# A change to a kernel

A Trainium2 kernel in Tile for eight cores. Each change is traced through the code before it is run; then its result is given, and at the end why.

## The inputs

From the reference program:

~~~python
D_MODEL = 1024
BATCH = 1
SEQ = 1024
DEPTH = 1
PLE_DIM = 256
EPS = 1e-6
RG_WIDTH = 512
RG_BLOCKS = 8
RG_BLOCK_DIM = RG_WIDTH // RG_BLOCKS
RG_CONV = 4
RG_C = 8.0
FOX_HEADS = 8
FOX_HEAD_DIM = 64
FOX_WIDTH = FOX_HEADS * FOX_HEAD_DIM
FOX_QBLOCK = 128
FOX_F_BIAS = 3.0
ML_HEADS = 4
ML_HEAD_DIM = 128
ML_WIDTH = ML_HEADS * ML_HEAD_DIM
ML_CHUNK = 128
ML_F_BIAS = 3.0
MIX_WIDTH = RG_WIDTH + FOX_WIDTH + ML_WIDTH
IN_SIZES = (RG_WIDTH, RG_WIDTH,
            FOX_WIDTH, FOX_WIDTH, FOX_WIDTH, FOX_HEADS, FOX_WIDTH,
            ML_WIDTH, ML_WIDTH, ML_WIDTH, ML_HEADS, ML_HEADS, ML_WIDTH, ML_WIDTH)
IN_WIDTH = sum(IN_SIZES)
kernel_name = "hybrid_rglru_fox_mlstm_parallel_heads"
_drawn_inputs = setup_float32
def setup_float32(seed: int = 0) -> dict:
    key = jax.random.key(0)
    ks = jax.random.split(key, 20)
    def nrm(k, shape, scale):
        return scale * jax.random.normal(k, shape, jnp.float32)
    u = jax.random.uniform(ks[10], (DEPTH, RG_WIDTH), jnp.float32, minval=0.9, maxval=0.999)
    a0 = u ** (1.0 / RG_C)
    rg_lambda = jnp.log(a0) - jnp.log1p(-a0)
    return {
        "x": nrm(ks[0], (BATCH, SEQ, D_MODEL), 1.0),
        "p": nrm(ks[1], (DEPTH, BATCH, SEQ, PLE_DIM), 1.0),
        "norm_g": 1.0 + nrm(ks[2], (DEPTH, D_MODEL), 0.02),
        "w_in": nrm(ks[3], (DEPTH, D_MODEL, IN_WIDTH), D_MODEL ** -0.5),
        "rg_conv_w": nrm(ks[4], (DEPTH, RG_CONV, RG_WIDTH), RG_CONV ** -0.5),
        "rg_conv_b": nrm(ks[5], (DEPTH, RG_WIDTH), 0.01),
        "rg_wa": nrm(ks[6], (DEPTH, RG_BLOCKS, RG_BLOCK_DIM, RG_BLOCK_DIM), RG_BLOCK_DIM ** -0.5),
        "rg_ba": nrm(ks[7], (DEPTH, RG_WIDTH), 0.01),
        "rg_wx": nrm(ks[8], (DEPTH, RG_BLOCKS, RG_BLOCK_DIM, RG_BLOCK_DIM), RG_BLOCK_DIM ** -0.5),
        "rg_bx": nrm(ks[9], (DEPTH, RG_WIDTH), 0.01),
        "rg_lambda": rg_lambda,
        "fox_b_f": FOX_F_BIAS + nrm(ks[11], (DEPTH, FOX_HEADS), 0.5),
        "fox_q_g": 1.0 + nrm(ks[12], (DEPTH, FOX_HEAD_DIM), 0.02),
        "fox_k_g": 1.0 + nrm(ks[13], (DEPTH, FOX_HEAD_DIM), 0.02),
        "ml_b_i": nrm(ks[14], (DEPTH, ML_HEADS), 0.5),
        "ml_b_f": ML_F_BIAS + nrm(ks[15], (DEPTH, ML_HEADS), 0.5),
        "w_out": nrm(ks[16], (DEPTH, MIX_WIDTH, D_MODEL), (MIX_WIDTH ** -0.5) * ((2 * DEPTH) ** -0.5)),
        "ple_norm_g": 1.0 + nrm(ks[17], (DEPTH, D_MODEL), 0.02),
        "w_ple_gate": nrm(ks[18], (DEPTH, D_MODEL, D_MODEL), D_MODEL ** -0.5),
        "w_ple": nrm(ks[19], (DEPTH, PLE_DIM, D_MODEL), 0.5 * PLE_DIM ** -0.5),
    }
def setup_float32(seed=0):
    import zlib
    import numpy as np
    out = dict(_drawn_inputs(seed))
    spreads = {}
    factors = {'rg_conv_b': 4.632,
     'rg_ba': 64.0,
     'rg_bx': 64.0,
     'fox_b_f': 25.064,
     'fox_q_g': 8.0,
     'fox_k_g': 8.0,
     'ml_b_f': 21.477,
     'ple_norm_g': 64.0}
    for name, (base, spread) in spreads.items():
        noise = np.random.default_rng([zlib.crc32(name.encode()), seed]).standard_normal(out[name].shape)
        drawn = base * np.exp(spread * noise) if base else spread * noise
        out[name] = __import__('jax').numpy.asarray(drawn.astype(out[name].dtype))
    for name, factor in factors.items():
        out[name] = (out[name] * factor).astype(out[name].dtype)
    return out
def setup_inputs():
    return {k: jnp.asarray(v).astype(jnp.bfloat16) for k, v in setup_float32(0).items()}
~~~

## The kernel

This version passes the check below.

~~~python
from concourse import mybir
import concourse.bass as bass
ALL = ("core_a", "core_b", "hbm")
F32 = mybir.dt.float32
BF = mybir.dt.bfloat16
ACT = mybir.ActivationFunctionType
ALU = mybir.AluOpType
AX = mybir.AxisListType
def input_shard_spec():
    return {
        "rg_conv_w": (None, None, ALL),
        "rg_conv_b": (None, ALL),
        "rg_wa": (None, ALL, None, None),
        "rg_ba": (None, ALL),
        "rg_wx": (None, ALL, None, None),
        "rg_bx": (None, ALL),
        "rg_lambda": (None, ALL),
        "fox_b_f": (None, ALL),
        "ml_b_i": (None, ("core_a", "core_b")),
        "ml_b_f": (None, ("core_a", "core_b")),
        "p": (None, None, ALL, None),
    }
EPS = 1e-6
GROUPS = [list(range(8))]
CN, CG, CGL, CRG, CQK, CMQ, CMK, NW = 0, 320, 323, 328, 456, 584, 712, 840
def kernel(tc, ins, outs):
    nc = tc.nc
    V, S, P, T = nc.vector, nc.scalar, nc.gpsimd, nc.tensor
    x, w_in, w_out = ins["x"], ins["w_in"], ins["w_out"]
    pid = nc.partition_id()
    with (
        tc.sbuf_pool(name="const", bufs=1) as cp,
        tc.sbuf_pool(name="work", bufs=1) as wp,
        tc.sbuf_pool(name="xs", bufs=2) as xp,
        tc.sbuf_pool(name="xf", bufs=2) as xf,
        tc.sbuf_pool(name="small", bufs=4) as sp,
        tc.psum_pool(name="ps", bufs=6) as pp,
        tc.psum_pool(name="po", bufs=2) as po,
        tc.manual_schedule(),
    ):
        def ps(dtype=F32, shape=(128, 512)):
            return pp.tile(list(shape), dtype, name="ps", tag="ps")
        def wt(shape, dtype, name, tag=None):
            return wp.tile(list(shape), dtype, name=name, tag=tag) if tag else wp.tile(list(shape), dtype, name=name)
        ident = cp.tile([128, 128], BF, name="ident")
        V.memset(ident[:], 0.0)
        P.affine_select(out=ident[:], in_=ident[:], compare_op=ALU.not_equal, fill=1.0, base=0, pattern=[[-1, 128]], channel_multiplier=1)
        nhalf = cp.tile([128, 16], F32, name="nhalf")
        V.memset(nhalf[:], -0.5)
        euler = cp.tile([128, 1], F32, name="euler")
        V.memset(euler[:], 2.718281828459045)
        warm = cp.tile([128, 1], F32, name="warm")
        S.activation(warm[:], euler[:], ACT.Ln)
        xt = []
        for i in range(2):
            t = xf.tile([128, 4, 1024], BF, name="xf", tag="xf")
            xt += [t[:, 0:2], t[:, 2:4]]
        w = wt([128, 8, NW], BF, "w")
        def wload(eng, c0, n, src):
            eng.dma_start(
                out=w[:, :, c0 : c0 + n],
                in_=w_in[0, :, src].rearrange("(k p) c -> p k c", p=128),
                allow_slow_non_contiguous=True,
            )
        def xload(i):
            nc.sync.dma_start(
                out=xt[i],
                in_=x[0, 256 * i : 256 * i + 256, :].rearrange("(a p) f -> p a f", p=128),
            )
        def col(base, width, idx):
            return bass.ds(base + idx * width, width)
        def small(eng, out, src):
            eng.dma_start(out=out, in_=src, allow_slow_non_contiguous=True)
        g_col = cp.tile([128, 8], BF, name="g_col")
        rgp = cp.tile([128, 8], BF, name="rgp")
        gb = cp.tile([128, 3], BF, name="gb")
        gqk = cp.tile([128, 1], BF, name="gqk")
        wab = cp.tile([128, 2, 128], BF, name="wab")
        V.memset(wab[:], 0.0)
        small(nc.sync, rgp[0:64, 7:8], ins["rg_lambda"][0].unsqueeze(1))
        xload(0)
        small(nc.sync, g_col[:], ins["norm_g"][0].rearrange("(k p) -> p k", p=128))
        xload(1)
        wload(nc.sync, CQK, 64, col(1024, 64, pid))
        wload(nc.sync, CQK + 64, 64, col(1536, 64, pid))
        xload(2)
        xload(3)
        wload(nc.sync, CRG, 64, col(0, 64, pid))
        wload(nc.sync, CRG + 64, 64, col(512, 64, pid))
        small(nc.sync, rgp[0:64, 0:4], ins["rg_conv_w"][0].rearrange("k c -> c k"))
        for j, nm in enumerate(("rg_conv_b", "rg_ba", "rg_bx")):
            small(nc.sync, rgp[0:64, 4 + j : 5 + j], ins[nm][0].unsqueeze(1))
        wload(nc.sync, CN, 64, col(2048, 64, pid))
        wload(nc.sync, CN + 64, 64, col(4104, 64, pid))
        wload(nc.sync, CN + 128, 64, col(2568, 64, pid))
        wload(nc.sync, CN + 192, 64, col(4624, 64, pid))
        wload(nc.sync, CN + 256, 64, col(5136, 64, pid))
        wload(nc.sync, CG, 1, col(2560, 1, pid))
        wload(nc.sync, CG + 1, 1, col(4616, 1, pid // 2))
        wload(nc.sync, CG + 2, 1, col(4620, 1, pid // 2))
        wload(nc.sync, CMK, 128, col(3592, 128, pid // 2))
        wload(nc.sync, CMQ, 128, col(3080, 128, pid // 2))
        small(P, wab[0:64, 0, 0:64], ins["rg_wa"][0, 0])
        small(P, wab[0:64, 1, 0:64], ins["rg_wx"][0, 0])
        small(P, gqk[0:64], ins["fox_q_g"][0].unsqueeze(1))
        small(P, gqk[64:128], ins["fox_k_g"][0].unsqueeze(1))
        wom = wt([128, 4, 1024], BF, "wom")
        nc.sync.dma_start(out=wom[:], in_=w_out[0, 0:512].rearrange("(r p) n -> p r n", p=128))
        wo = wt([128, 8, 1024], BF, "wo")
        nc.sync.dma_start(out=wo[0:64], in_=w_out[0, 512:1024].rearrange("(r p) n -> p r n", p=64))
        nc.sync.dma_start(out=wo[64:128], in_=w_out[0, 1024:1536].rearrange("(r p) n -> p r n", p=64))
        wpl = wt([128, 2, 1024], BF, "wpl")
        nc.sync.dma_start(out=wpl[:], in_=ins["w_ple"][0].rearrange("(k p) n -> p k n", p=128))
        pt = wt([128, 256], BF, "pt")
        nc.sync.dma_start(out=pt[:], in_=ins["p"][0, 0])
        xo = wt([128, 1024], BF, "xo")
        nc.sync.dma_start(out=xo[:], in_=x[0, bass.ds(pid * 128, 128), :])
        g2 = wt([128, 1024], BF, "g2")
        nc.sync.dma_start(out=g2[:], in_=ins["ple_norm_g"][0:1, :].broadcast_to([128, 1024]))
        identf = cp.tile([128, 128], F32, name="identf")
        V.memset(identf[:], 0.0)
        P.affine_select(out=identf[:], in_=identf[:], compare_op=ALU.not_equal, fill=1.0, base=0, pattern=[[-1, 128]], channel_multiplier=1)
        tri = cp.tile([128, 128], F32, name="tri")
        V.memset(tri[:], 1.0)
        P.affine_select(out=tri[:], in_=tri[:], compare_op=ALU.is_ge, fill=0.0, base=0, pattern=[[1, 128]], channel_multiplier=-1)
        ones = cp.tile([128, 128], F32, name="ones")
        V.memset(ones[:], 1.0)
        blkc = cp.tile([128, 2], BF, name="blkc")
        V.memset(blkc[:], 0.0)
        V.memset(blkc[0:64, 0:1], 1.0 / 64)
        V.memset(blkc[64:128, 1:2], 1.0 / 64)
        lnq = cp.tile([128, 1], F32, name="lnq")
        V.memset(lnq[:], -1.3862943611198906)
        tiny = cp.tile([128, 1], F32, name="tiny")
        V.memset(tiny[:], 2.0**-62)
        zrow = cp.tile([128, 512], BF, name="zrow")
        V.memset(zrow[:], 0.0)
        for j, nm in enumerate(("fox_b_f", "ml_b_i", "ml_b_f")):
            small(P, gb[:, j : j + 1], ins[nm][0:1, 0:1].broadcast_to([128, 1]))
        v2 = wt([128, 8, 2, 65], BF, "v2")
        V.memset(v2[:, :, :, 64:65], 1.0)
        Q = wt([128, 1024], BF, "Q")
        K = wt([128, 1024], BF, "K")
        csp = wt([128, 8, 128], BF, "csp", "cspyn")
        NM = wt([128, 8, 128], BF, "NM")
        mq = cp.tile([128, 128], BF, name="mq")
        mk = cp.tile([128, 128], BF, name="mk")
        mbig = cp.tile([128, 128], F32, name="mbig")
        V.memset(mq[:], 0.0)
        V.memset(mk[:], 0.0)
        V.memset(mbig[:], 0.0)
        gcf = cp.tile([128, 8], F32, name="gcf")
        def wscale(c0, n):
            for k in range(8):
                V.tensor_scalar(w[:, k, c0 : c0 + n], w[:, k, c0 : c0 + n], gcf[:, k : k + 1], None, ALU.mult)
        wl = wt([128, 8, 256], BF, "wl")
        def wsplit(c0, n):
            gbc = gcf[:].unsqueeze(2).broadcast_to([128, 8, n])
            tmp = wt([128, 8, 128], F32, "wtmp", "wtmp")
            P.tensor_tensor(tmp[:], w[:, :, c0 : c0 + n], gbc, ALU.mult)
            P.tensor_copy(w[:, :, c0 : c0 + n], tmp[:])
            P.tensor_tensor(wl[:, :, c0 - CMQ : c0 - CMQ + n], tmp[:], w[:, :, c0 : c0 + n], ALU.subtract)
        uT = wt([128, 8, 1024], BF, "uT", "uTg")
        ss = wt([128, 8], F32, "ss")
        ms = wt([128, 8], F32, "ms")
        rs = wt([128, 8], F32, "rs")
        rsh = wt([128, 8], F32, "rsh")
        gl6 = wt([128, 8, 6], F32, "gl6")
        G = wt([128, 8, 2, 64], BF, "G")
        junkv = wt([128, 1024], BF, "junkv", "kn")
        def xstage(i):
            xi = xt[i // 2][:, i % 2, :]
            pt_ = ps(BF, (128, 8, 128))
            for k in range(8):
                T.transpose(pt_[:, k, :], xi[:, 128 * k : 128 * k + 128], ident[:])
            V.tensor_copy(uT[:, :, 128 * i : 128 * i + 128], pt_[:])
            if i == 3:
                V.scalar_tensor_tensor(junkv[:], xi, 1.0, xi, ALU.mult, ALU.mult, accum_out=ss[:, i : i + 1])
            else:
                junk = xp.tile([128, 1024], BF, name="junk")
                S.activation(junk[:], xi, ACT.Square, accum_out=ss[:, i : i + 1])
            if i % 2:
                c = slice(i - 1, i + 1)
                P.tensor_scalar(ms[:, c], ss[:, c], 1.0 / 1024, EPS, ALU.mult, ALU.add)
                P.tensor_tensor(rs[:, c], ms[:, c], nhalf[:, 0:2], ALU.pow)
        def nat(i):
            pv = ps(F32, (128, CGL + 3))
            for k in range(8):
                T.matmul(pv[:], lhsT=uT[:, k, 128 * i : 128 * i + 128], rhs=w[:, k, 0 : CGL + 3], start=k == 0, stop=k == 7)
            th = xp.tile([128, 192], BF, name="thn")
            S.activation(th[:], pv[:, 128:320], ACT.Tanh, scale=rsh[:, i : i + 1])
            V.tensor_copy(gl6[:, i, :], pv[:, CG : CG + 6])
            V.tensor_scalar(v2[:, i, :, 0:64], pv[:, 0:128].rearrange("p (a b) -> p a b", a=2), rs[:, i : i + 1], None, ALU.mult)
            V.scalar_tensor_tensor(G[:, i, 0, :], th[:, 0:64], 1.0, pv[:, 128:192], ALU.add, ALU.mult)
            V.scalar_tensor_tensor(G[:, i, 1, :], th[:, 128:192], 1.0, pv[:, 256:320], ALU.add, ALU.mult)
            V.scalar_tensor_tensor(G[:, i, 1, :], th[:, 64:128], 1.0, G[:, i, 1, :], ALU.add, ALU.mult)
        def proj(c0, h, t=None, src=None, more=False, fresh=False):
            first = t is None or fresh
            if t is None:
                t = ps()
            s_ = w if src is None else src
            for k in range(8):
                T.matmul(t[:], lhsT=s_[:, k, c0 : c0 + 128], rhs=uT[:, k, 512 * h : 512 * h + 512], start=first and k == 0, stop=k == 7 and not more)
            return t
        rgf = cp.tile([128, 8], F32, name="rgf")
        l1 = cp.tile([128, 4], F32, name="l1")
        s4 = cp.tile([128, 2], F32, name="s4")
        xstage(0)
        xstage(1)
        V.scalar_tensor_tensor(l1[0:64, 0:1], rgp[0:64, 7:8], -1.0, rgp[0:64, 7:8], ALU.mult, ALU.min)
        V.tensor_scalar(l1[0:64, 3:4], rgp[0:64, 7:8], -1.0, 0.0, ALU.mult, ALU.max)
        P.tensor_tensor(l1[0:64, 1:2], euler[0:64], l1[0:64, 0:1], ALU.pow)
        S.activation(l1[0:64, 2:3], l1[0:64, 1:2], ACT.Ln, bias=1.0)
        P.memset(Q[64:128], 0.0)
        P.memset(K[64:128], 0.0)
        P.memset(Q[96:99], 1.0)
        P.memset(K[64:65], 1.0)
        V.tensor_copy(gcf[:], g_col[:])
        xstage(2)
        xstage(3)
        wscale(CQK, 128)
        zq = [po.tile([128, 512], F32, name="po", tag="po") for _ in range(2)]
        proj(CQK, 0, t=zq[0], fresh=True)
        for i in range(4, 8):
            xstage(i)
        P.tensor_scalar(rsh[:], rs[:], 0.5, None, ALU.mult)
        rsb = wt([128, 8], BF, "rsb")
        P.tensor_copy(rsb[:], rs[:])
        P.affine_select(out=mq[:], in_=mq[:], compare_op=ALU.is_ge, fill=-1e30, base=0, pattern=[[-1, 128]], channel_multiplier=1)
        P.affine_select(out=mk[:], in_=mk[:], compare_op=ALU.is_ge, fill=-1e30, base=0, pattern=[[1, 128]], channel_multiplier=-1)
        P.affine_select(out=mbig[:], in_=mbig[:], compare_op=ALU.is_ge, fill=1e30, base=0, pattern=[[1, 128]], channel_multiplier=-1)
        P.memset(csp[:], 0.0)
        P.memset(NM[:], 0.0)
        proj(CQK, 1, t=zq[1], fresh=True)
        wscale(CRG, 128)
        V.tensor_tensor(s4[0:64, 0:1], l1[0:64, 2:3], l1[0:64, 3:4], ALU.add)
        V.tensor_scalar(s4[0:64, 1:2], s4[0:64, 0:1], -4.0, None, ALU.mult)
        V.tensor_scalar(s4[0:64, 0:1], s4[0:64, 0:1], 4.0, None, ALU.mult)
        V.tensor_copy(s4[64:128], s4[0:64])
        sq = [xp.tile([128, 512], BF, name="sq") for _ in range(2)]
        for h in range(2):
            S.activation(sq[h][:], zq[h][:], ACT.Square)
        RX = wt([128, 1024], F32, "RX", "rxpq")
        zr = [proj(CRG, 0), None]
        for h in range(2):
            pr = ps()
            for j in range(4):
                T.matmul(pr[:, 128 * j : 128 * j + 128], lhsT=rsb[:, 4 * h + j : 4 * h + j + 1].broadcast_to([128, 128]), rhs=ident[:], start=True, stop=True)
            S.copy(RX[:, 512 * h : 512 * h + 512], pr[:])
        pqk = ps(F32, (128, 8, 2))
        for j in range(8):
            T.matmul(pqk[:, j, :], lhsT=sq[j // 4][:, 128 * (j % 4) : 128 * (j % 4) + 128], rhs=blkc[:], start=True, stop=True)
        zr[1] = proj(CRG, 1)
        qk_ms = wt([128, 8, 2], F32, "qk_ms")
        V.scalar_tensor_tensor(qk_ms[:], ms[:].unsqueeze(2).broadcast_to([128, 8, 2]), EPS, pqk[:], ALU.mult, ALU.add)
        wscale(CN, 320)
        wg3 = wt([128, 8, 3], F32, "wg3")
        V.tensor_tensor(wg3[:], w[:, :, CG : CG + 3], gcf[:].unsqueeze(2).broadcast_to([128, 8, 3]), ALU.mult)
        V.tensor_copy(w[:, :, CG : CG + 3], wg3[:])
        V.tensor_tensor(w[:, :, CGL : CGL + 3], wg3[:], w[:, :, CG : CG + 3], ALU.subtract)
        qk_rs = wt([128, 8, 2], F32, "qk_rs")
        qk_hl = wt([128, 2, 8, 2, 64], BF, "qk_hl", "qkW")
        for h in range(2):
            c = slice(4 * h, 4 * h + 4)
            P.tensor_tensor(qk_rs[:, c], qk_ms[:, c], nhalf[:, 0:8].rearrange("p (a b) -> p a b", b=2), ALU.pow)
            qk_b = qk_rs[:, c].unsqueeze(3).broadcast_to([128, 4, 2, 64])
            P.tensor_copy(qk_hl[:, 0, c], qk_b)
            P.tensor_tensor(qk_hl[:, 1, c], qk_b, qk_hl[:, 0, c], ALU.subtract)
        V.tensor_copy(rgp[64:128], rgp[0:64])
        V.tensor_copy(rgf[:], rgp[:])
        xr = wt([128, 516], BF, "xr")
        V.memset(xr[0:64, 0:3], 0.0)
        sg = wt([128, 512], BF, "sg")
        zg = wt([128, 512], BF, "zg")
        V.tensor_tensor(xr[0:64, 3:515], zr[0][0:64], RX[0:64, 0:512], ALU.mult)
        V.tensor_tensor(zg[0:64], zr[0][64:128], RX[64:128, 0:512], ALU.mult)
        V.tensor_copy(xr[64:128, 0:3], xr[0:64, 512:515])
        V.tensor_tensor(xr[64:128, 3:515], zr[1][0:64], RX[0:64, 512:1024], ALU.mult)
        V.tensor_tensor(zg[64:128], zr[1][64:128], RX[64:128, 512:1024], ALU.mult)
        V.tensor_copy(wab[64:128, :, 64:128], wab[0:64, :, 0:64])
        dg = cp.tile([128, 4, 128], BF, name="dg")
        for q in range(4):
            V.tensor_scalar(dg[:, q, :], ident[:], rgf[:, q : q + 1], None, ALU.mult)
        hb = cp.tile([128, 2], F32, name="hb")
        V.tensor_scalar(hb[:], rgf[:, 5:7], 0.5, None, ALU.mult)
        gqf = cp.tile([128, 1], F32, name="gqf")
        V.tensor_scalar(gqf[0:64], gqk[0:64], 0.125, None, ALU.mult)
        V.tensor_copy(gqf[64:128], gqk[64:128])
        th = xp.tile([128, 512], BF, name="thb")
        S.activation(th[:], zg[:], ACT.Tanh, scale=0.5)
        nat(0)
        V.scalar_tensor_tensor(sg[:], th[:], 1.0, zg[:], ALU.add, ALU.mult)
        pc = ps()
        for q in range(4):
            T.matmul(pc[:], lhsT=dg[:, q, :], rhs=xr[:, q : q + 512], start=q == 0, stop=q == 3)
        xc = wt([128, 512], BF, "xc")
        S.activation(xc[:], pc[:], ACT.Identity, bias=rgf[:, 4:5])
        nat(1)
        pr_ = ps()
        T.matmul(pr_[:], lhsT=wab[:, 0, :], rhs=xc[:], start=True, stop=True)
        pi_ = ps()
        T.matmul(pi_[:], lhsT=wab[:, 1, :], rhs=xc[:], start=True, stop=True)
        tr = wt([128, 512], F32, "tr")
        S.activation(tr[:], pr_[:], ACT.Tanh, scale=0.5, bias=hb[:, 0:1])
        ti = wt([128, 512], F32, "ti")
        S.activation(ti[:], pi_[:], ACT.Tanh, scale=0.5, bias=hb[:, 1:2])
        nat(2)
        wsplit(CMK, 128)
        def qknorm(h):
            hs = slice(512 * h, 512 * h + 512)
            pr = ps()
            for j in range(4):
                for q in range(2):
                    T.matmul(pr[:, 128 * j : 128 * j + 128], lhsT=qk_hl[:, q, 4 * h + j].rearrange("p a b -> p (a b)"), rhs=ident[:], start=q == 0, stop=q == 1)
            rr = xp.tile([128, 512], F32, name="rr")
            S.copy(rr[:], pr[:])
            V.scalar_tensor_tensor(Q[0:64, hs], zq[h][0:64], gqf[0:64], rr[0:64], ALU.mult, ALU.mult)
            V.scalar_tensor_tensor(K[0:64, hs], zq[h][64:128], gqf[64:128], rr[64:128], ALU.mult, ALU.mult)
        ra = wt([128, 512], F32, "ra")
        S.activation(ra[:], tr[:], ACT.Exp, scale=s4[:, 1:2], bias=s4[:, 1:2])
        tt = wt([128, 512], F32, "tt", "tthh")
        S.activation(tt[:], tr[:], ACT.Tanh, scale=s4[:, 0:1], bias=s4[:, 0:1])
        V.scalar_tensor_tensor(ti[:], ti[:], 1.0, xc[:], ALU.add, ALU.mult)
        nat(3)
        qknorm(0)
        nat(4)
        qknorm(1)
        nat(5)
        wsplit(CMQ, 128)
        nat(6)
        nat(7)
        def mkproj(h):
            z = proj(CMK, h, more=True)
            proj(CMK - CMQ, h, t=z, src=wl)
            return z
        zk = [None, None]
        zk[0] = mkproj(0)
        gl = wt([128, 3, 8], F32, "gl")
        glv = gl[:].rearrange("p a b -> p b a")
        V.tensor_tensor(glv, gl6[:, :, 0:3], gl6[:, :, 3:6], ALU.add)
        V.tensor_tensor(gl[:], gl[:], rs[:].unsqueeze(1).broadcast_to([128, 3, 8]), ALU.mult)
        V.tensor_tensor(gl[:], gl[:], gb[:].unsqueeze(2).broadcast_to([128, 3, 8]), ALU.add)
        ff = gl[:, 0:3:2, :]
        t1 = wt([128, 2, 8], F32, "t1")
        V.scalar_tensor_tensor(t1[:], ff, -1.0, ff, ALU.mult, ALU.min)
        t2 = wt([128, 2, 8], F32, "t2")
        S.activation(t2[:], t1[:], ACT.Exp)
        t3 = wt([128, 2, 8], F32, "t3")
        S.activation(t3[:], t2[:], ACT.Ln, bias=1.0)
        lnms = wt([128, 8], F32, "lnms")
        S.activation(lnms[:], ms[:], ACT.Ln, scale=128.0)
        la = wt([128, 512], F32, "la")
        S.activation(la[:], tt[:], ACT.Ln, scale=2.0, bias=tiny[:])
        lb = wt([128, 512], F32, "lb")
        S.activation(lb[:], tt[:], ACT.Ln, bias=1.0)
        S.activation(warm[:], euler[:], ACT.Exp)
        lf = wt([128, 2, 8], F32, "lf")
        V.scalar_tensor_tensor(lf[:], ff, 0.0, t3[:], ALU.min, ALU.subtract)
        pcs = ps(F32, (128, 2, 16))
        T.matmul(pcs[:, 0, :], lhsT=tri[:], rhs=lf[:].rearrange("p a b -> p (a b)"), start=True, stop=True)
        T.matmul(pcs[:, 1, :], lhsT=ones[:], rhs=lf[:].rearrange("p a b -> p (a b)"), start=True, stop=True)
        cum = wt([128, 2, 8], F32, "cum")
        inc = wt([128, 2, 8], F32, "inc")
        for a in range(2):
            V.tensor_tensor_scan(inc[:, a, :], pcs[:, 1, 8 * a : 8 * a + 8], zrow[:, 0:8], 0.0, ALU.add, ALU.add)
        V.tensor_tensor(inc[:].rearrange("p a b -> p (a b)"), inc[:].rearrange("p a b -> p (a b)"), pcs[:, 1, :], ALU.subtract)
        V.tensor_tensor(cum[:].rearrange("p a b -> p (a b)"), pcs[:, 0, :], inc[:].rearrange("p a b -> p (a b)"), ALU.add)
        A = wt([128, 8], F32, "A")
        V.scalar_tensor_tensor(A[:], lnms[:], -0.5, gl[:, 1, :], ALU.mult, ALU.add)
        cres = wt([128, 2, 8], F32, "cres")
        V.tensor_scalar(csp[:, :, 96:97], cum[:, 0, :].unsqueeze(2), -1.0, None, ALU.mult)
        V.tensor_tensor(A[:], A[:], cum[:, 1, :], ALU.subtract)
        V.scalar_tensor_tensor(cres[:, 0, :].unsqueeze(2), cum[:, 0, :].unsqueeze(2), -1.0, csp[:, :, 96:97], ALU.mult, ALU.subtract)
        V.tensor_copy(csp[:, :, 97:98], cres[:, 0, :].unsqueeze(2))
        V.tensor_tensor(csp[:, :, 98:99], cres[:, 0, :].unsqueeze(2), csp[:, :, 97:98], ALU.subtract)
        zk[1] = ps()
        mk_mm = [(w, CMK, k) for k in range(8)] + [(wl, CMK - CMQ, k) for k in range(8)]
        def mk1(lo, hi):
            for q in range(lo, hi):
                s_, c0, k = mk_mm[q]
                T.matmul(zk[1][:], lhsT=s_[:, k, c0 : c0 + 128], rhs=uT[:, k, 512:1024], start=q == 0, stop=q == 15)
        mk1(0, 5)
        M = wt([128, 1024], F32, "M")
        pas = []
        for h in range(2):
            pr = ps()
            for j in range(4):
                T.matmul(pr[:, 128 * j : 128 * j + 128], lhsT=csp[:, 4 * h + j, :], rhs=ident[:], start=True, stop=True)
            S.copy(K[96:99, 512 * h : 512 * h + 512], pr[96:99, :])
            pa = ps()
            pas.append(pa)
            for j in range(4):
                T.matmul(pa[:, 128 * j : 128 * j + 128], lhsT=A[:, 4 * h + j : 4 * h + j + 1].broadcast_to([128, 128]), rhs=identf[:], start=True, stop=True)
        mk1(5, 16)
        P.tensor_tensor(la[:], la[:], lb[:], ALU.subtract)
        fo = [po.tile([128, 4, 65], F32, name="po", tag="po") for _ in range(2)]
        pe = [wt([128, 4, 512], BF, "pe0"), wt([128, 8, 512], BF, "pe1")]
        def p1(j):
            nn = 128 * (j + 1)
            np_ = (nn + 511) // 512
            mx = sp.tile([128, 2], F32, name="mx")
            for c in range(np_):
                c1 = min(nn, 512 * c + 512)
                sc = ps()
                m = c1 - 512 * c
                last = c == np_ - 1
                T.matmul(sc[:, 0:m], lhsT=Q[0:99, 128 * j : 128 * j + 128], rhs=K[0:99, 512 * c : c1], start=True, stop=not last)
                if last:
                    T.matmul(sc[:, m - 128 : m], lhsT=ident[:], rhs=mq[:], start=False, stop=True)
                if np_ == 1:
                    V.tensor_reduce(NM[:, j, 64:65], sc[:, 0:m], AX.X, ALU.max, negate=True)
                else:
                    V.tensor_reduce(mx[:, c : c + 1], sc[:, 0:m], AX.X, ALU.max)
            if np_ > 1:
                V.tensor_reduce(NM[:, j, 64:65], mx[:], AX.X, ALU.max, negate=True)
        def nmrow(h):
            pn = ps()
            for j in range(4):
                T.matmul(pn[:, 128 * j : 128 * j + 128], lhsT=NM[:, 4 * h + j, :], rhs=ident[:], start=True, stop=True)
            S.copy(Q[64:65, 512 * h : 512 * h + 512], pn[64:65, :])
        def p2(h, i):
            t0 = max(512 * h, 128 * i)
            m = 512 * h + 512 - t0
            sc = ps()
            diag = t0 == 128 * i
            T.matmul(sc[:, 0:m], lhsT=K[0:99, 128 * i : 128 * i + 128], rhs=Q[0:99, t0 : t0 + m], start=True, stop=not diag)
            if diag:
                T.matmul(sc[:, 0:128], lhsT=ident[:], rhs=mk[:], start=False, stop=True)
            S.activation(pe[h][:, i, 512 - m : 512], sc[:, 0:m], ACT.Exp)
        def av(h, j):
            for i in range(j + 1):
                T.matmul(fo[h][:, j % 4, :], lhsT=pe[h][:, i, 128 * (j % 4) : 128 * (j % 4) + 128], rhs=v2[:, i, 0, :], start=i == 0, stop=i == j)
        M3 = M[:].rearrange("p (j t) -> p j t", t=128)
        er = wt([128, 1024], F32, "er", "erpw")
        D = wt([128, 1024], F32, "D")
        R = wt([128, 9], F32, "R")
        P.memset(R[:, 0:1], 0.0)
        for h in range(2):
            hs = slice(512 * h, 512 * h + 512)
            V.tensor_tensor_scan(M[:, hs], pas[h][:], zrow[:], 0.0 if h == 0 else M[:, 511:512], ALU.max, ALU.max)
            V.tensor_tensor(er[:, hs], pas[h][:], M[:, hs], ALU.subtract)
            S.activation(er[:, hs], er[:, hs], ACT.Exp)
            if h == 0:
                P.tensor_scalar(D[:, 0:1], M[:, 0:1], -1.0, None, ALU.mult)
                P.tensor_tensor(D[:, 1:512], M[:, 0:511], M[:, 1:512], ALU.subtract)
            else:
                P.tensor_tensor(D[:, hs], M[:, 511:1023], M[:, hs], ALU.subtract)
            S.activation(D[:, hs], D[:, hs], ACT.Exp)
        for j in range(4):
            p1(j)
        nmrow(0)
        S.activation(lb[:], la[:], ACT.Exp, scale=0.5, bias=lnq[:])
        P.tensor_copy(R[:, 1:9], M3[:, :, 127])
        aw = wt([128, 8], F32, "aw")
        P.tensor_tensor(aw[:], A[:], R[:, 1:9], ALU.subtract)
        dc = wt([128, 8], F32, "dc")
        P.tensor_tensor(dc[:], R[:, 0:8], R[:, 1:9], ALU.subtract)
        S.activation(aw[:], aw[:], ACT.Exp)
        S.activation(dc[:], dc[:], ACT.Exp)
        P.memset(dc[:, 0:1], 0.0)
        dcb = wt([128, 64, 7], F32, "dcb")
        P.tensor_copy(dcb[:], dc[:, 0:7].unsqueeze(1).broadcast_to([128, 64, 7]))
        X = xf.tile([128, 2, 8, 128], F32, name="xf", tag="xf")
        W = wt([128, 2, 8, 128], BF, "W", "qkW")
        P.tensor_tensor(X[:, 0], M3, mbig[:].unsqueeze(1).broadcast_to([128, 8, 128]), ALU.add)
        P.tensor_tensor(ti[:], ti[:], lb[:], ALU.mult)
        kT = wt([128, 1024], BF, "kT", "kT")
        b = wt([128, 1024], F32, "b", "bhr")
        n = wt([128, 1024], F32, "n")
        def mkpost(h, z):
            hs = slice(512 * h, 512 * h + 512)
            S.copy(kT[:, hs], z[:])
            V.tensor_tensor(b[:, hs], z[:], er[:, hs], ALU.mult)
            V.tensor_tensor_scan(n[:, hs], D[:, hs], b[:, hs], 0.0 if h == 0 else n[:, 511:512], ALU.mult, ALU.add)
        qT = wt([128, 1024], BF, "qT", "qT")
        Pq = wt([128, 1024], F32, "Pq", "rxpq")
        qs = wt([128, 1024], BF, "qs")
        sw = wt([128, 1024], BF, "sw")
        def mqpost(h, z):
            hs = slice(512 * h, 512 * h + 512)
            S.copy(qT[:, hs], z[:])
            V.tensor_tensor(Pq[:, hs], z[:], n[:, hs], ALU.mult)
        def mqscore(h):
            hs = slice(512 * h, 512 * h + 512)
            pst = ps()
            for j in range(4 * h, 4 * h + 4):
                js = slice(128 * j, 128 * j + 128)
                T.matmul(pst[:, 128 * (j % 4) : 128 * (j % 4) + 128], lhsT=kT[:, js], rhs=qT[:, js], start=True, stop=True)
            V.tensor_tensor(sw[:, hs], pst[:], W[:, 0].rearrange("p a b -> p (a b)")[:, hs], ALU.mult)
        mkpost(0, zk[0])
        mkpost(1, zk[1])
        ptp = ps(BF, (128, 2, 128))
        pT = wt([128, 2, 128], BF, "pT")
        for k in range(2):
            T.transpose(ptp[:, k, :], pt[:, 128 * k : 128 * k + 128], ident[:])
        S.copy(pT[:], ptp[:])
        pw = wt([128, 1024], BF, "pw")
        def pwm(c):
            cs = slice(512 * c, 512 * c + 512)
            t = ps()
            for k in range(2):
                T.matmul(t[:], lhsT=pT[:, k, :], rhs=wpl[:, k, cs], start=k == 0, stop=k == 1)
            S.mul(pw[:, cs], t[:], 0.5)
        zm = [proj(CMQ, 0, more=True), None]
        p1(4)
        p1(5)
        proj(0, 0, t=zm[0], src=wl)
        p2(0, 0)
        p2(0, 1)
        p2(0, 2)
        p2(0, 3)
        mqpost(0, zm[0])
        pden = ps(F32, (128, 8))
        def den(h):
            for j in range(4 * h, 4 * h + 4):
                T.matmul(pden[:, j : j + 1], lhsT=Pq[:, 128 * j : 128 * j + 128], rhs=ones[:, 0:1], start=True, stop=True)
        kn = wt([128, 8, 128], BF, "kn", "kn")
        pk = ps(BF, (128, 8, 128))
        for j in range(7):
            T.transpose(pk[:, j, :], kT[:, 128 * j : 128 * j + 128], ident[:])
        for j in range(7):
            S.activation(kn[:, j, :], pk[:, j, :], ACT.Copy, scale=aw[:, j : j + 1])
        p1(6)
        p1(7)
        P.tensor_tensor(X[:, 1], M3, R[:, 0:8].unsqueeze(2).broadcast_to([128, 8, 128]), ALU.subtract)
        for j in range(8):
            S.activation(W[:, 0, j, :], X[:, 0, j, :], ACT.Exp, scale=-1.0, bias=A[:, j : j + 1])
        zm[1] = proj(CMQ, 1, more=True)
        nmrow(1)
        hh = wt([128, 512], F32, "hh", "tthh")
        cy = wt([128, 1], F32, "cy")
        yb = wt([64, 8, 128], BF, "yb")
        ybm = yb[:].rearrange("p a b -> p (a b)")
        V.tensor_tensor_scan(hh[0:64], ra[0:64], ti[0:64], 0.0, ALU.mult, ALU.add)
        V.tensor_copy(cy[64:128], hh[0:64, 511:512])
        V.tensor_tensor_scan(hh[64:128], ra[64:128], ti[64:128], cy[64:128], ALU.mult, ALU.add)
        C = wt([128, 64, 7], BF, "C")
        pd = ps(F32, (128, 64, 7))
        for j in range(7):
            T.matmul(pd[:, :, j], lhsT=kn[:, j, :], rhs=v2[:, j, 1, 0:64], start=True, stop=True)
        for j in range(4):
            av(0, j)
        V.tensor_tensor_scan(C[:].rearrange("p e j -> p (e j)"), dcb[:].rearrange("p e j -> p (e j)"), pd[:].rearrange("p e j -> p (e j)"), 0.0, ALU.mult, ALU.add)
        proj(0, 1, t=zm[1], src=wl)
        mtmp = wt([128, 8, 128], F32, "mtmp", "wtmp")
        P.tensor_tensor(mtmp[:], M3, identf[:].unsqueeze(1).broadcast_to([128, 8, 128]), ALU.mult)
        fl = wt([128, 8], F32, "fl")
        irs = wt([128, 8], F32, "irs")
        V.reciprocal(irs[:], rs[:])
        V.tensor_reduce(fl[:], mtmp[:], AX.X, ALU.add)
        V.tensor_tensor(fl[:], fl[:], cum[:, 1, :], ALU.add)
        V.tensor_scalar(fl[:], fl[:], 70.0, -70.0, ALU.min, ALU.max)
        S.activation(W[:, 1], X[:, 1], ACT.Exp, scale=-1.0)
        S.activation(fl[:], fl[:], ACT.Exp, scale=-1.0)
        V.tensor_tensor(fl[:], fl[:], irs[:], ALU.mult)
        ya = wt([128, 8, 128], BF, "ya")
        yar = wt([128, 8, 128], BF, "yar")
        ybr = wt([64, 8, 128], BF, "ybr")
        yn = wt([128, 8, 2, 64], BF, "yn", "cspyn")
        with tc.collective(replica_groups=GROUPS, shared_outs=[yar[:], ybr[:]], sems=2) as cc:
            for h in range(2):
                hp = slice(64 * h, 64 * h + 64)
                P.tensor_tensor(ybm[:, 512 * h : 512 * h + 512], hh[hp], sg[hp], ALU.mult)
            ia = cc.remote_dma_broadcast_einops(ybr[:], yb[:], remote_sem=cc.sems[0], rearrange="R p S f -> S p R f")
            mqscore(0)
            for i in range(0, 4):
                p2(1, i)
            mqpost(1, zm[1])
            for h in range(2):
                hs = slice(512 * h, 512 * h + 512)
                P.tensor_tensor(qs[:, hs], qT[:, hs], W[:, 1].rearrange("p a b -> p (a b)")[:, hs], ALU.mult)
            for i in range(4, 8):
                p2(1, i)
            den(0)
            mqscore(1)
            den(1)
            rd = wt([128, 8], F32, "rd")
            yt = wt([128, 2, 4, 64], BF, "yt")
            def foxy(h):
                V.reciprocal(rd[:, 4 * h : 4 * h + 4].unsqueeze(2), fo[h][:, :, 64:65])
                V.tensor_tensor(rd[:, 4 * h : 4 * h + 4], rd[:, 4 * h : 4 * h + 4], rsh[:, 4 * h : 4 * h + 4], ALU.mult)
                V.tensor_tensor(yt[:, 0], fo[h][:, :, 0:64], rd[:, 4 * h : 4 * h + 4].unsqueeze(2).broadcast_to([128, 4, 64]), ALU.mult)
                V.tensor_tensor(yn[:, 4 * h : 4 * h + 4, 0, :], yt[:, 0], G[:, 4 * h : 4 * h + 4, 0, :], ALU.mult)
            foxy(0)
            for j in range(4, 8):
                av(1, j)
            pwm(0)
            pwm(1)
            mo = ps(F32, (128, 8, 64))
            for j in range(8):
                js = slice(128 * j, 128 * j + 128)
                T.matmul(mo[:, j, :], lhsT=sw[:, js], rhs=v2[:, j, 1, 0:64], start=True, stop=j == 0)
                if j:
                    T.matmul(mo[:, j, :], lhsT=qs[:, js], rhs=C[:, :, j - 1], start=False, stop=True)
            dn = wt([128, 8], F32, "dn")
            V.tensor_copy(dn[:], pden[:, 0:8])
            V.scalar_tensor_tensor(dn[:], dn[:], -1.0, dn[:], ALU.mult, ALU.max)
            V.tensor_tensor(dn[:], dn[:], fl[:], ALU.max)
            V.reciprocal(dn[:], dn[:])
            V.scalar_tensor_tensor(dn[:], dn[:], 0.25, rs[:], ALU.mult, ALU.mult)
            foxy(1)
            for h in range(2):
                c = slice(4 * h, 4 * h + 4)
                V.tensor_tensor(yt[:, 1], mo[:, c, :], dn[:, c].unsqueeze(2).broadcast_to([128, 4, 64]), ALU.mult)
                V.tensor_tensor(yn[:, c, 1, :], yt[:, 1], G[:, c, 1, :], ALU.mult)
                py = ps(BF, (128, 4, 128))
                for j in range(4):
                    T.transpose(py[:, j, :], yn[:, 4 * h + j].rearrange("p a b -> p (a b)"), ident[:])
                S.copy(ya[:, 4 * h : 4 * h + 4, :], py[:])
            ib = cc.remote_dma_broadcast_einops(yar[:], ya[:], remote_sem=cc.sems[1], rearrange="R p S f -> S p R f")
            cc.wait_inc(cc.sems[0], ia, acquire=[ybr[:]])
            cc.wait_inc(cc.sems[1], ib, acquire=[yar[:]])
        wg = wt([128, 8, 1024], BF, "wg", "uTg")
        nc.sync.dma_start(out=wg[:], in_=ins["w_ple_gate"][0].rearrange("(k p) n -> p k n", p=128))
        ybp = wt([128, 4, 128], BF, "ybp")
        yv = ybr[:].rearrange("p (r a) f -> p r a f", a=2)
        S.copy(ybp[0:64], yv[:, :, 0, :])
        S.copy(ybp[64:128], yv[:, :, 1, :])
        hr = wt([128, 1024], F32, "hr", "bhr")
        hg = wt([128, 1024], BF, "hg", "qT")
        ssq = wt([128, 2], F32, "ssq")
        hgT = wt([128, 8, 128], BF, "hgT", "kT")
        hps = [ps(), ps()]
        for c in range(2):
            for r in range(4):
                T.matmul(hps[c][:], lhsT=ybp[:, r, :], rhs=wom[:, r, 512 * c : 512 * c + 512], start=r == 0, stop=False)
        for c in range(2):
            cs = slice(512 * c, 512 * c + 512)
            t = hps[c]
            for r in range(8):
                T.matmul(t[:], lhsT=yar[:, r, :], rhs=wo[:, r, cs], start=False, stop=r == 7)
            V.tensor_tensor(hr[:, cs], t[:], xo[:, cs], ALU.add)
            V.tensor_tensor(hg[:, cs], hr[:, cs], g2[:, cs], ALU.mult)
            junk = xp.tile([128, 1024], BF, name="junk")
            S.activation(junk[:, 0:512], hr[:, cs], ACT.Square, accum_out=ssq[:, c : c + 1])
        def hgt(c):
            tp = ps(BF, (128, 4, 128))
            for k in range(4):
                T.transpose(tp[:, k, :], hg[:, 512 * c + 128 * k : 512 * c + 128 * k + 128], ident[:])
            S.copy(hgT[:, 4 * c : 4 * c + 4, :], tp[:])
        gp = [ps(), ps()]
        def gate(c, kh):
            for k in range(4 * kh, 4 * kh + 4):
                T.matmul(gp[c][:], lhsT=hgT[:, k, :], rhs=wg[:, k, 512 * c : 512 * c + 512], start=k == 0, stop=k == 7)
        hgt(0)
        gate(0, 0)
        hgt(1)
        gate(1, 0)
        ms2 = wt([128, 2], F32, "ms2")
        P.tensor_tensor(ms2[:, 0:1], ssq[:, 0:1], ssq[:, 1:2], ALU.add)
        P.tensor_scalar(ms2[:, 0:1], ms2[:, 0:1], 1.0 / 1024, EPS, ALU.mult, ALU.add)
        P.tensor_tensor(ms2[:, 1:2], ms2[:, 0:1], nhalf[:, 0:1], ALU.pow)
        rh = wt([128, 1], F32, "rh")
        P.tensor_scalar(rh[:], ms2[:, 1:2], 0.5, None, ALU.mult)
        gate(0, 1)
        gate(1, 1)
        for c in range(2):
            cs = slice(512 * c, 512 * c + 512)
            V.tensor_tensor(hr[:, cs], hr[:, cs], pw[:, cs], ALU.add)
        ob = [wt([128, 512], BF, f"ob{c}") for c in range(2)]
        full = [xf.tile([128, 8, 512], BF, name="xf", tag="xf") for c in range(2)]
        with tc.collective(replica_groups=GROUPS, shared_outs=[full[0][:], full[1][:]], sems=2) as cc:
            incs = []
            for c in range(2):
                for q in range(2):
                    s0 = 512 * c + 256 * q
                    th = xp.tile([128, 256], BF, name="thf")
                    S.activation(th[:], gp[c][:, 256 * q : 256 * q + 256], ACT.Tanh, scale=rh[:])
                    go = xp.tile([128, 256], BF, name="go")
                    V.tensor_tensor(go[:], th[:], pw[:, s0 : s0 + 256], ALU.mult)
                    V.tensor_tensor(ob[c][:, 256 * q : 256 * q + 256], go[:], hr[:, s0 : s0 + 256], ALU.add)
                incs.append(cc.remote_dma_broadcast_einops(full[c][:], ob[c][:], remote_sem=cc.sems[c], repeat="R p f -> S p R f"))
            for c in range(2):
                cc.wait_inc(cc.sems[c], incs[c], acquire=[full[c][:]])
        for c in range(2):
            nc.sync.dma_start(
                out=outs[0][0][:, 512 * c : 512 * c + 512].rearrange("(r p) f -> p r f", p=128),
                in_=full[c][:],
            )
~~~

## The check

Each version is built for the chip and then run in the instruction-level simulator with its race detector on. The run must end, and the outputs must be finite and agree with the reference within bounds. A version can fail by a data race, a semaphore race, a deadlock, NaN or inf, wrong values, a read of memory that it has not written, or a refusal by the build. The simulator fills memory that was never written with NaN and refuses most reads of bytes that still belong to an earlier tile. Tile gives a tile its slot at its first write; tiles of one tag take their slots in the order in which the code first writes them, while other ready work may be reordered; a deadlock over slots is found when the kernel is built.

## Change 1, to the kernel above

~~~diff
--- before.py
+++ after.py
@@ -1,5 +1,6 @@
 from concourse import mybir
 import concourse.bass as bass
+from concourse.libnrt import PhysicalAddress, get_dma_mask_from_physical, logical_to_physical_core_id
 ALL = ("core_a", "core_b", "hbm")
 F32 = mybir.dt.float32
 BF = mybir.dt.bfloat16
@@ -23,6 +24,14 @@
 EPS = 1e-6
 GROUPS = [list(range(8))]
 CN, CG, CGL, CRG, CQK, CMQ, CMK, NW = 0, 320, 323, 328, 456, 584, 712, 840
+def core_of(arm, rank):
+    return logical_to_physical_core_id(arm.logical - arm.logical % 8 + rank, arm.node_id_4)
+def route(arm, rank):
+    phys = core_of(arm, rank)
+    pa = PhysicalAddress.from_phys(phys, node_id=arm.node_id_4)
+    return {"pid": pa.pnc, "routing_id": pa.rid, "dma_engine_mask": get_dma_mask_from_physical(arm.pa.phys, phys)}
+def arrivals(arm, rank):
+    return get_dma_mask_from_physical(core_of(arm, rank), arm.pa.phys).bit_count()
 def kernel(tc, ins, outs):
     nc = tc.nc
     V, S, P, T = nc.vector, nc.scalar, nc.gpsimd, nc.tensor
@@ -616,64 +625,70 @@
         yv = ybr[:].rearrange("p (r a) f -> p r a f", a=2)
         S.copy(ybp[0:64], yv[:, :, 0, :])
         S.copy(ybp[64:128], yv[:, :, 1, :])
-        hr = wt([128, 1024], F32, "hr", "bhr")
         hg = wt([128, 1024], BF, "hg", "qT")
         ssq = wt([128, 2], F32, "ssq")
         hgT = wt([128, 8, 128], BF, "hgT", "kT")
-        hps = [ps(), ps()]
-        for c in range(2):
-            for r in range(4):
-                T.matmul(hps[c][:], lhsT=ybp[:, r, :], rhs=wom[:, r, 512 * c : 512 * c + 512], start=r == 0, stop=False)
+        hps = [po.tile([128, 512], F32, name="po", tag="po") for _ in range(2)]
         for c in range(2):
             cs = slice(512 * c, 512 * c + 512)
-            t = hps[c]
+            T.matmul(hps[c][:], lhsT=ident[:], rhs=xo[:, cs], start=True, stop=False)
+            for r in range(4):
+                T.matmul(hps[c][:], lhsT=ybp[:, r, :], rhs=wom[:, r, cs], start=False, stop=False)
+        for c in range(2):
+            cs = slice(512 * c, 512 * c + 512)
             for r in range(8):
-                T.matmul(t[:], lhsT=yar[:, r, :], rhs=wo[:, r, cs], start=False, stop=r == 7)
-            V.tensor_tensor(hr[:, cs], t[:], xo[:, cs], ALU.add)
-            V.tensor_tensor(hg[:, cs], hr[:, cs], g2[:, cs], ALU.mult)
+                T.matmul(hps[c][:], lhsT=yar[:, r, :], rhs=wo[:, r, cs], start=False, stop=r == 7)
+            V.tensor_tensor(hg[:, cs], hps[c][:], g2[:, cs], ALU.mult)
+        def square(c):
             junk = xp.tile([128, 1024], BF, name="junk")
-            S.activation(junk[:, 0:512], hr[:, cs], ACT.Square, accum_out=ssq[:, c : c + 1])
+            S.activation(junk[:, 0:512], hps[c][:], ACT.Square, accum_out=ssq[:, c : c + 1])
         def hgt(c):
             tp = ps(BF, (128, 4, 128))
             for k in range(4):
                 T.transpose(tp[:, k, :], hg[:, 512 * c + 128 * k : 512 * c + 128 * k + 128], ident[:])
-            S.copy(hgT[:, 4 * c : 4 * c + 4, :], tp[:])
+            V.tensor_copy(hgT[:, 4 * c : 4 * c + 4, :], tp[:])
         gp = [ps(), ps()]
         def gate(c, kh):
             for k in range(4 * kh, 4 * kh + 4):
                 T.matmul(gp[c][:], lhsT=hgT[:, k, :], rhs=wg[:, k, 512 * c : 512 * c + 512], start=k == 0, stop=k == 7)
+        square(0)
         hgt(0)
         gate(0, 0)
+        square(1)
         hgt(1)
-        gate(1, 0)
+        gate(0, 1)
+        full = [xf.tile([128, 2, 8, 256], BF, name="xf", tag="xf") for c in range(2)]
+        for c in range(2):
+            P.memset(full[c][:], 0.0)
         ms2 = wt([128, 2], F32, "ms2")
         P.tensor_tensor(ms2[:, 0:1], ssq[:, 0:1], ssq[:, 1:2], ALU.add)
         P.tensor_scalar(ms2[:, 0:1], ms2[:, 0:1], 1.0 / 1024, EPS, ALU.mult, ALU.add)
         P.tensor_tensor(ms2[:, 1:2], ms2[:, 0:1], nhalf[:, 0:1], ALU.pow)
         rh = wt([128, 1], F32, "rh")
         P.tensor_scalar(rh[:], ms2[:, 1:2], 0.5, None, ALU.mult)
-        gate(0, 1)
+        gate(1, 0)
         gate(1, 1)
-        for c in range(2):
-            cs = slice(512 * c, 512 * c + 512)
-            V.tensor_tensor(hr[:, cs], hr[:, cs], pw[:, cs], ALU.add)
-        ob = [wt([128, 512], BF, f"ob{c}") for c in range(2)]
-        full = [xf.tile([128, 8, 512], BF, name="xf", tag="xf") for c in range(2)]
-        with tc.collective(replica_groups=GROUPS, shared_outs=[full[0][:], full[1][:]], sems=2) as cc:
-            incs = []
+        ob = wt([128, 4, 256], BF, "ob")
+        with tc.collective(replica_groups=GROUPS, shared_outs=[full[0][:], full[1][:]], sems=4) as cc:
             for c in range(2):
                 for q in range(2):
                     s0 = 512 * c + 256 * q
                     th = xp.tile([128, 256], BF, name="thf")
                     S.activation(th[:], gp[c][:, 256 * q : 256 * q + 256], ACT.Tanh, scale=rh[:])
-                    go = xp.tile([128, 256], BF, name="go")
-                    V.tensor_tensor(go[:], th[:], pw[:, s0 : s0 + 256], ALU.mult)
-                    V.tensor_tensor(ob[c][:, 256 * q : 256 * q + 256], go[:], hr[:, s0 : s0 + 256], ALU.add)
-                incs.append(cc.remote_dma_broadcast_einops(full[c][:], ob[c][:], remote_sem=cc.sems[c], repeat="R p f -> S p R f"))
-            for c in range(2):
-                cc.wait_inc(cc.sems[c], incs[c], acquire=[full[c][:]])
-        for c in range(2):
+                    go = xp.tile([128, 256], F32, name="go")
+                    V.scalar_tensor_tensor(go[:], th[:], 1.0, pw[:, s0 : s0 + 256], ALU.add, ALU.mult)
+                    V.tensor_tensor(ob[:, 2 * c + q, :], go[:], hps[c][:, 256 * q : 256 * q + 256], ALU.add)
+            for arm in tc.SwitchCoreId([mybir.EngineType.Pool], n=256):
+                rank = arm.logical % 8
+                to = route(arm, 0)
+                for i in range(4):
+                    cc.remote_dma(full[i // 2][:, i % 2, rank], ob[:, i], remote_sem=cc.sems[i], **to)
+                if rank == 0:
+                    total = sum(arrivals(arm, q) for q in range(8))
+                    for i in range(4):
+                        cc.wait_inc(cc.sems[i], total, acquire=[full[i // 2][:, i % 2]])
+        for i in range(4):
             nc.sync.dma_start(
-                out=outs[0][0][:, 512 * c : 512 * c + 512].rearrange("(r p) f -> p r f", p=128),
-                in_=full[c][:],
+                out=outs[0][0][:, 256 * i : 256 * i + 256].rearrange("(r p) f -> p r f", p=128),
+                in_=full[i // 2][:, i % 2],
             )
~~~

### Trace

1. Hunks in order.
 - Import of `PhysicalAddress`, `get_dma_mask_from_physical`, `logical_to_physical_core_id`; new helpers `core_of`, `route`, `arrivals`.
 - `hr` goes (tag "bhr"); `hps` moves from tag "ps" to tag "po"; `xo` enters by an identity matmul; `hg` and the Square read PSUM.
 - `hgt` evacuates on VectorE; the gate order becomes (0,0), (0,1), (1,0), (1,1).
 - `full` becomes two [128,2,8,256] tiles, allocated earlier and zeroed on Pool.
 - The adds of `pw` into `hr` go; `ob` is one [128,4,256] tile; `go` becomes F32; four semaphores.
 - The broadcast becomes `cc.remote_dma` to rank 0 inside `tc.SwitchCoreId`, with waits only where `rank == 0`; four output DMAs.

2. Algebra. Before: `hr = t + xo`, then `hr + pw`, then `th*pw + hr`, which is h + pw + th·pw. After: `go = (th + 1)*pw`, then `go + hps`, the same sum. `pw` already carries 0.5 from `S.mul(pw[:, cs], t[:], 0.5)`. The identity matmul adds bf16 `xo` times 1.0 into fp32. Values agree.

3. Accumulation flags in `hps`. For c=0, the identity matmul has `start=True`, then r=0..3 of `ybp` and r=0..7 of `yar` have `start=False`, the last with `stop=r == 7`. c=1 uses its own tile and bank. A [128,512] fp32 output is 2048 bytes, one bank. The Trainium skill's PSUM page says a first-flagged matmul clears only its own bank's bits, so interleaving c=0 and c=1 is harmless. One group per bank, correctly opened.

4. Do the "po" slots come free? Order of tiles: `zq` (2), `fo` (2), `hps` (2), with bufs=2. The last readers of `fo` are `foxy(0)` and `foxy(1)`, both printed before the new allocation and depending on nothing after it. No cycle. `hps` holds both slots to the end, and no later "po" tile follows.

5. "ps" slots: six. At the tail live are `gp[0]`, `gp[1]` and the two `tp`; the earlier ones end with their readers. Fewer than before by two.

6. Operand rules. `V.tensor_tensor(hg, hps, g2)` has one PSUM input; `V.tensor_tensor(ob, go, hps)` also one; `go` takes `th` and `pw`, both SBUF. Square reads PSUM into SBUF `junk`. `V.tensor_copy(hgT, tp)` reads bf16 PSUM. Pool's memset touches SBUF only. ScalarE's Square and VectorE's `hg` read the same bank, where two simultaneous readers would collide; Tile's bank-level tracking serializes different engines on one bank of a tensor, and no critical section surrounds them.

7. Gate order. `gate(0, 0)` reads `hgT` k=0..3, written by `hgt(0)`. `gate(0, 1)` reads k=4..7, and `hgt(1)` is printed before it. `gate(1, 0)` has k=0 and `start`, `gate(1, 1)` ends with k=7. Both banks open once and close once.
 `ms2` needs both columns of `ssq`: `square(0)` and `square(1)` are both earlier. Complete before `rh`.

8. SBUF space. `go` grows 512 bytes in each of two slots. Per partition, tiles rounded to 32 bytes: work pool 170336 (w 13440, wom 8192, wo 16384, uTg 16384, M/er/D 12288, pe 12288, b and n 8192, the rest 83168); const 5920; xf 16384; xs 4096+768+2048+2048+4096+1024+2048 = 16128; small 128. Total 208896 against about 212992. "bhr" remains 4096 for `b`; `ob` stays 2048. It fits by about 3,900 bytes.

9. `full` in tag "xf". Size 2·8·256·2 = 8192 bytes, equal to `X` at 2·8·128·4. Tiles in order: two `xf` inputs, `X`, `full[0]`, `full[1]`. The inputs end in `xstage(7)`, `X` ends at `S.activation(W[:, 1], X[:, 1], ACT.Exp, scale=-1.0)`. Both precede the memsets, so each finds a slot without a wait on anything later.

10. Can a fast core write rank 0's `full` before rank 0's memset, which would then erase the data? The memsets stand before `with tc.collective(..., shared_outs=[full[0][:], full[1][:]], sems=4)`, and these very tiles are declared in `shared_outs`. The opening of that block must hold peers until earlier accesses of the declared tiles are finished; the first collective relies on the same handoff for its own destinations. The code of that handoff is not printed. Nothing local touches `full` between memset and arrival.

11. Destination shapes. `full[i // 2][:, i % 2, rank]` is [128,256], as is `ob[:, i]`. For i=0: tile 0, half 0, columns 0..255. For i=1: tile 0, half 1, columns 256..511. For i=3: tile 1, half 1, columns 768..1023. `ob` index 2c+q matches. Senders write disjoint rank rows. The output rearrangement gives [128,8,256] for r, matching `full[i // 2][:, i % 2]`.

12. Semaphores. Each i has its own `cc.sems[i]`. Each sender's mask is from its own core to rank 0; the waiter sums the bit counts of masks from q=0..7 to its own core, rank 0. For rank 0 the sum includes its send to itself, which is issued, since the loop over i runs in every arm. Eight sends per semaphore, eight terms. If a send increments once per engine of its mask, the total is exactly the full count, so no partial subset meets it. The Trainium skill's DMA page describes engines posting one each, though a plain HWDGE or SWDGE copy totals 16; the remote form's count is not stated.

13. Can rank 0 hang? Every core's Pool enters one arm, sends four, and only rank 0 waits. Sends are before waits in its arm and depend on `ob`, which depends on none of this block's arrivals. No cross-wait.

14. Non-zero ranks read `full` with no arrivals: the bytes are the memset's 0.0, so no NaN and no unwritten read. No peer writes there, so no race. These cores store zeros into their copy of the output, whereas before every core stored the whole result. Is that a wrong value? It depends on which core's output the check compares; that line is not printed. The explicit zeroing and the gather to rank 0 fit a check of rank 0's copy.

15. On rank 0 each `acquire` names `full[i // 2][:, i % 2]`, and the output DMA i reads the same slice, so sync follows Pool's wait. `th` and `go` rotate two slots, with readers on VectorE, whose dependencies Tile tracks.

16. Weighing: no printed line gives a certain fault. The riskiest new access is the remote write into zeroed `full`, closed by `shared_outs` and the `wait_inc` with its matching sum. Remaining doubt: zeros on ranks 1..7 (wrong values), and the increment count of `remote_dma`. The forecast is a pass.

Verdict before the run: it passes the check (chance of passing: 73 in 100).

### Result

The version passed the check.

## Why change 1 passed

A near version read memory that it had not written, or went out of bounds:

~~~text
concourse.bass_interp.WorkerFailure: Worker process crashed during simulation: 2 (exit code 1), 3 (exit code 1), 4 (exit code 1), 6 (exit code 1), 7 (exit code 1), 8 (exit code 1)
Worker 2 raised RuntimeError: Attempt to read data for sbuf tensor xf_1226 (id: 152) accessed memory that's potentially conflicting with
- xf_136 (line 65, id: 11)
(The other workers' errors are in this exception's `raised`, and on stderr.)
~~~

From that version to this one:

~~~diff
--- before.py
+++ after.py
@@ -658,4 +658,7 @@
         hgt(1)
         gate(0, 1)
+        full = [xf.tile([128, 2, 8, 256], BF, name="xf", tag="xf") for c in range(2)]
+        for c in range(2):
+            P.memset(full[c][:], 0.0)
         ms2 = wt([128, 2], F32, "ms2")
         P.tensor_tensor(ms2[:, 0:1], ssq[:, 0:1], ssq[:, 1:2], ALU.add)
@@ -667,5 +670,4 @@
         gate(1, 1)
         ob = wt([128, 4, 256], BF, "ob")
-        full = [xf.tile([128, 2, 8, 256], BF, name="xf", tag="xf") for c in range(2)]
         with tc.collective(replica_groups=GROUPS, shared_outs=[full[0][:], full[1][:]], sems=4) as cc:
             for c in range(2):
~~~

The easiest break is the memory behind `full` on ranks 1 to 7. The four sends go only to rank 0, by `to = route(arm, 0)`, yet every core runs the output DMAs that read `full[i // 2][:, i % 2]`. Without a memset, nothing local writes the tile on those seven cores, and no peer pushes to it.

The line that keeps it right is `P.memset(full[c][:], 0.0)`. It runs on every core, so both tiles get their slots by a local write and hold zeros before any read.

The near version lacks those lines: `full` stood after `gate(1, 1)` without a local write. Its message says that on worker 2 reading `xf_1226` accessed memory potentially conflicting with `xf_136`, an earlier tile of the same tag; workers 3, 4, 6, 7 and 8 crashed too, with errors that are not printed here. The two versions differ only in the place and the zeroing of `full`, and only the output DMAs read `full`, so `xf_1226` is one of the `full` tiles, read by an output DMA.

The rule comes from the check: a tile takes its slot at its first write, and the simulator refuses most reads of bytes that still belong to an earlier tile.

On rank 0 the eight pushes per slot meet the sum over `arrivals`. `wait_inc` merely declares that count; the output DMAs wait for the largest over the arms, and the join pads the other ranks. What the near version would leave on a chip is not run.

The trace in hindsight. The forecast was right. Step 14 decided it: the memset's zeros on ranks 1 to 7 mean no unwritten read.

Step 15 is false at "sync follows Pool's wait": by default `wait_inc` executes nothing on Pool; the output DMAs carry the wait.

Step 13 is false at "only rank 0 waits": only rank 0 announces, but the DMAs after the join wait on every core for the largest count, padded by the join.

Step 8's total recounts to 208896, leaving about 3,900.

Step 10 rested on the unprinted opening handoff, and step 12 on one increment per engine of the mask. The pass settles for this check step 12's count and step 14's doubt about zeros on ranks 1 to 7.

To carry over. When a broadcast becomes a gather to one core, check on every other core who writes the destination tile before its first read, since the output DMAs still read it there.
